# A change to a kernel

A Trainium2 kernel in raw Bass. Each change is traced through the code before it is run; then its result is given, and at the end why.

## The inputs

From the reference program:

~~~python
D_MODEL = 1024
BATCH = 1
SEQ = 512
DEPTH = 2
HEAD_DIM = 64
N_HEADS_TOTAL = D_MODEL // HEAD_DIM
N_HEADS_SB = N_HEADS_TOTAL // 4
N_HEADS_MOBA = N_HEADS_TOTAL // 2
N_GROUPS_GMLP = N_HEADS_TOTAL - N_HEADS_SB - N_HEADS_MOBA
W_SB = N_HEADS_SB * HEAD_DIM
W_MOBA = N_HEADS_MOBA * HEAD_DIM
W_GMLP = N_GROUPS_GMLP * HEAD_DIM
D_MIX = W_SB + W_MOBA + W_GMLP
IN_COLS = 3 * W_SB + 3 * W_MOBA + 2 * W_GMLP
SB_Q_BLOCK = 128
MOBA_BLOCK = 256
MOBA_TOPK = 3
MOBA_Q_CHUNK = 16
GMLP_CHUNK = 128
ROPE_THETA = 500000.0
ROT_DIM = HEAD_DIM // 4
N_EXPERT_GROUPS = 4
EXPERTS_PER_GROUP = 8
N_EXPERTS = N_EXPERT_GROUPS * EXPERTS_PER_GROUP
D_EXPERT = D_MODEL // 2
MOE_TOP_K = 2
MOE_BLOCK = 256
NORM_EPS = 1e-6
OUT_SCALE = (2 * DEPTH) ** -0.5
kernel_name = "hybrid_stickbreak_moba_gmlp_hmoe"
~~~

The reference program's inputs, by name, type and shape:

~~~text
x: float32 [1, 512, 1024]
positions: int32 [1, 512]
w_in: float32 [2, 1024, 2816]
w_out: float32 [2, 1024, 1024]
g_mix_norm: float32 [2, 1024]
g_head_norm: float32 [2, 16, 64]
g_gmlp_vnorm: float32 [2, 4, 64]
w_spatial: float32 [2, 4, 128, 128]
b_spatial: float32 [2, 4, 128]
g_ffn_norm: float32 [2, 1024]
w_router_group: float32 [2, 1024, 4]
w_router_expert: float32 [2, 1024, 32]
w_expert_gate: float32 [2, 32, 1024, 512]
w_expert_up: float32 [2, 32, 1024, 512]
w_expert_down: float32 [2, 32, 512, 1024]
g_final: float32 [1024]
~~~

## The kernel

This version passes the check below. Parts that the changes do not touch are left out, as marked.

~~~python
import contextlib
import numpy as np
import concourse.bass as bass
from concourse import mybir
F32 = mybir.dt.float32
F32R = mybir.dt.float32r
I32 = mybir.dt.int32
U32 = mybir.dt.uint32
ACT = mybir.ActivationFunctionType
ALU = mybir.AluOpType
AX = mybir.AxisListType
P = 128
DEPTH, SEQ, D = 2, 512, 1024
NT = SEQ // P
KD = D // P
# ... lines 16 to 26 stand in the diff
TM_GROUPS = ((768, 512, 2), (256, 512, 2), (0, 256, 1))
TM_CHUNKS = 5
QK_CHUNKS = 6
OUT_CHUNKS = 4
MIX_CHUNKS = TM_CHUNKS + QK_CHUNKS + OUT_CHUNKS
MIX_UNITS = 2 * MIX_CHUNKS
QK_UNIT = 2 * TM_CHUNKS
OUT_UNIT = QK_UNIT + 2 * QK_CHUNKS
RAW_SLOTS = 6
NE, NG, EPG = 32, 4, 8
FE = D // 2
KF = FE // P
ROWS_T = 96
MORE = (2 * SEQ - 2) // ROWS_T
# ... lines 41 to 45 left out
C_IDENT, C_ROT, C_NEG, C_TRI8, C_ONE8, C_LOW, C_BEFORE, C_ONES = (P * n for n in range(8))
# ... lines 47 to 50 left out
C_COLS = C_LIMIT + MAX_R - 1
# ... lines 52 to 54 left out
NR = NG + NE
# ... lines 56 to 58 left out
def build(nc, x_d, pos_d, mix_d, lay_d, gv_d, gffn_d, wg_d, wu_d, wd_d, gfin_d, const_d, out_d):
# ... lines 60 to 64 left out
    with contextlib.ExitStack() as ctx:
        def sb(name, shape, dt=F32):
            return ctx.enter_context(nc.sbuf_tensor(name, shape, dt))
        def sem(name):
            return ctx.enter_context(nc.semaphore(name))
        X = sb("X", [P, NT, D])
        ROWS = sb("ROWS", [P, NT, D])
        HT_HI = sb("HT_HI", [P, KD, SEQ], F32R)
        HT_LO = sb("HT_LO", [P, KD, SEQ], F32R)
        TM = sb("TM", [P, NT, TM_CHUNKS * 256])
        RAW = sb("RAW", [P, RAW_SLOTS, CHUNK])
        W_HI = sb("W_HI", [P, W_SLOTS, UNIT], F32R)
# ... lines 77 to 84 stand in the diff
        C = sb("C", [P, C_COLS])
        WR_HI = sb("WR_HI", [P, KD, NR], F32R)
# ... lines 87 to 99 stand in the diff
        YB = TM[0:ROWS_T, 1, 0:D]
        SIL = TM[0:ROWS_T, 2, 0:FE]
        ACTED = TM[0:ROWS_T, 2, FE:2 * FE]
        XT_HI = HT_HI[:, 0:2, :].rearrange("p a n -> p (a n)")[:, 0:KD * ROWS_T].rearrange("p (k t) -> p k t", k=KD)
        XT_LO = HT_LO[:, 0:2, :].rearrange("p a n -> p (a n)")[:, 0:KD * ROWS_T].rearrange("p (k t) -> p k t", k=KD)
        AT_HI = HT_HI[:, 2, 0:KF * ROWS_T].rearrange("p (k t) -> p k t", k=KF)
        AT_LO = HT_LO[:, 2, 0:KF * ROWS_T].rearrange("p (k t) -> p k t", k=KF)
        GATHER = RAW[:, 0:4, :].rearrange("p a (b d) -> p (a b) d", d=D)
        IDENT = C[:, C_IDENT:C_IDENT + P]
        XT_PS = PS[:, 4:6, 0:KD * ROWS_T // 2].rearrange("p b (k t) -> p b k t", t=ROWS_T)
        AT_PS = PS[:, 6, 0:KF * ROWS_T].rearrange("p (k t) -> p k t", k=KF)
        def two(x):
            return x.rearrange("p (b k) t -> p b k t", b=2)
        first = sem("lay_loaded")
        lay_loaded = first
        raw_in = [sem(f"raw_in{s}") for s in range(RAW_SLOTS)]
        grow_in = sem("grow_in")
        hi_done, lo_done, mm_done = sem("hi_done"), sem("lo_done"), sem("mm_done")
        ss_done, ms_done, rstd_done = sem("ss_done"), sem("ms_done"), sem("rstd_done")
        sq_done, sq_used = sem("sq_done"), sem("sq_used")
        root_done = sem("root_done")
        rows_done, tr_done, ht_hi, ht_lo = sem("rows_done"), sem("tr_done"), sem("ht_hi"), sem("ht_lo")
        tm_out = sem("tm_out")
        gelu_done, gv_ready, spatial_done, spatial_out = (
# ... lines 124 to 133 stand in the diff
        dve_ss = sem("dve_ss")
        gexp_in, gexp, ranks_in, ranks, slots, table = (
            sem("gexp_in"), sem("gexp"), sem("ranks_in"), sem("ranks"), sem("slots"), sem("table"))
        scattered = sem("scattered")
        xs_in, xs_t, xt_ready = sem("xs_in"), sem("xs_t"), sem("xt_ready")
        sil_done, act_done, at_t, at_hi, at_lo, xt_hi = (
            sem("sil_done"), sem("act_done"), sem("at_t"), sem("at_hi"), sem("at_lo"), sem("xt_hi"))
        y_copied, y_stored = sem("y_copied"), sem("y_stored")
        act_own, dve_own = sem("act_own"), sem("dve_own")
        last = sem("layer_sems_end")
        zeroed = sem("zeroed")
        scatter_in = sem("scatter_in")
        gather_in = [sem(f"gather_in{i}") for i in range(NT)]
        consts_in, setup, out_stored, gfin_in = sem("consts_in"), sem("setup"), sem("out_stored"), sem("gfin_in")
        fin_ss, fin_ms, fin_rstd, fin_rows = sem("fin_ss"), sem("fin_ms"), sem("fin_rstd"), sem("fin_rows")
        zero_count = []
        class Own:
            def __init__(self, eng, s):
                self.eng, self.s, self.base, self.n = eng, s, 0, 0
            def __call__(self, ins):
                self.n += 1
                ins.then_inc(self.s, 1)
                self.eng.wait_ge(self.s, self.base + self.n)
            def at(self, start, i, per):
                self.base, self.n = start + i * per, 0
        def product3(pe, out, a_hi, a_lo, b_hi, b_lo, start, stop):
            pe.matmul(out, a_hi, b_hi, start=start, stop=False)
            pe.matmul(out, a_hi, b_lo, start=False, stop=False)
            return pe.matmul(out, a_lo, b_hi, start=False, stop=stop)
        with nc.Block() as block:
            @block.sync
            def _(sp):
                sp.dma_start(A[:, 0, :].bitcast(I32), pos_d.partition_broadcast(P)).then_inc(consts_in, 16)
                sp.dma_start(C[:], const_d).then_inc(consts_in, 16)
                sp.dma_start(X[:], x_d.rearrange("(i p) d -> p i d", p=P)).then_inc(consts_in, 16)
# ... lines 169 to 174 left out
            def _(dve):
                n = [1]
                def own(ins):
                    n[0] += 1
                    ins.then_inc(setup, 1)
                    dve.wait_ge(setup, n[0])
# ... lines 181 to 199 left out
        with nc.Fori(0, DEPTH) as l:
            with nc.Block() as block:
                @block.sync
                def _(sp):
# ... lines 204 to 206 left out
                    fill = 4 * P
# ... lines 208 to 275 left out
                            tile(t, expert_of(t - NE), expert_of(t - NE - 1), expert_of(t - NE + 1))
                        last_tile(TILES - 1, expert_of(MORE - 1), expert_of(MORE - 2))
                        sp.wait_ge(xs_in, 16 * (TILES + 1))
                    sp.wait_ge(xs_in, 16 * (NE + 1))
                @block.gpsimd
                def _(pool):
                    def root(n, cols):
                        pool.wait_ge(ms_done, 2 * n - 1 if n == 1 else 4)
# ... lines 284 to 298 stand in the diff
                    pool.wait_ge(slots, 1)
                    for s in range(2):
                        for i in range(NT):
                            pool.indirect_dma_start(
                                out=xs_d, out_offset=bass.IndirectOffsetOnAxis(SLOT[:, s, i:i + 1], 0),
                                in_=ROWS[:, i, :], in_offset=None).then_inc(scatter_in, 16)
                    pool.wait_ge(y_stored, 16 * (NE + 1))
                    pool.wait_ge(table, 1)
# ... lines 307 to 315 left out
                def _(act):
                    own = Own(act, act_own)
                    def copy(out, in_, **kw):
                        return act.activation(out, in_, ACT.Copy, **kw)
                    def split_hi(u):
                        c = u // 2
                        act.wait_ge(raw_in[c % RAW_SLOTS], 16 * (c // RAW_SLOTS + 1))
                        if u >= W_SLOTS:
                            act.wait_ge(mm_done, u - W_SLOTS + 1)
                        copy(W_HI[:, u % W_SLOTS, :], RAW[:, c % RAW_SLOTS, UNIT * (u % 2):UNIT * (u % 2 + 1)]) \
                            .then_inc(hi_done, 1)
# ... lines 327 to 333 left out
                    def transposed_hi(s, gains):
                        for k in range(KD):
                            act.wait_ge(tr_done, KD * s + k + 1)
                            kw = {} if gains is None else {"scale": LP[:, gains + k:gains + k + 1]}
                            copy(HT_HI[:, k, :], PS[:, k % 2, :], **kw).then_inc(ht_hi, 1)
# ... lines 339 to 341 left out
                    for u in range(2):
                        split_hi(u)
                    transposed_hi(0, L_GMIX)
                    for u in range(2, 4):
                        split_hi(u)
                    u = 0
                    for g, (col, width, chunks) in enumerate(TM_GROUPS):
                        for _ in range(2 * chunks):
                            split_hi(u + W_SLOTS)
                            u += 1
                        b = 4 * (g % 2)
                        act.wait_ge(mm_done, u)
                        copy(TM[:, :, col:col + width], PS[:, b:b + NT, 0:width]).then_inc(tm_out, 1)
                        if g == 0:
                            act.wait_ge(tm_out, 1)
                            act.activation(TM[:, :, 768:1280], TM[:, :, 768:1280], ACT.Gelu_apprx_tanh) \
# ... lines 358 to 410 stand in the diff
                        act.activation(A[:, 2 * (i % 2):2 * (i % 2) + 2, :].rearrange("p a n -> p (a n)"), ROWS[:, i, :],
                                       ACT.Square).then_inc(sq_done, 1)
                    roots(3, NT * N_HEADS)
                    transposed_hi(1, L_GHEAD)
                    for u in range(MIX_UNITS - W_SLOTS, MIX_UNITS):
                        split_hi(u)
                    act.wait_ge(x_added, 2)
                    squares()
                    copy(WR_HI[:], LP[:, L_WR:L_COLS].rearrange("p (k n) -> p k n", n=NR)).then_inc(wr_hi, 1)
                    def split_own(t, u):
                        c = MIX_CHUNKS + u // 2
                        act.wait_ge(raw_in[c % RAW_SLOTS], 16 * (t + (c // RAW_SLOTS + 1)))
                        act.wait_ge(mm_done, t * OWN_UNITS + (MIX_UNITS + u - W_SLOTS + 1))
                        copy(W_HI[:, (MIX_UNITS + u) % W_SLOTS, :],
# ... lines 425 to 427 left out
                    act.activation(A[:, 0, 0:NT * NG], A[:, 0, 0:NT * NG], ACT.Exp).then_inc(gexp, 1)
                    act.wait_ge(gexp_in, 2)
                    act.activation(GATE[:, 1, :], GATE[:, 1, :], ACT.Exp).then_inc(gexp, 1)
                    act.sem_inc(y_stored, 16)
                    def rows_hi(t):
                        act.wait_ge(xs_t, t + 1)
                        copy(two(XT_HI), XT_PS).then_inc(xt_hi, 1)
                    def silu(t):
                        act.wait_ge(mm_done, t * OWN_UNITS + MIX_UNITS)
                        act.activation(SIL, PS[0:ROWS_T, 0, :], ACT.Silu).then_inc(sil_done, 1)
                    def store(t, down):
                        act.wait_ge(mm_done, down)
                        act.wait_ge(y_stored, 16 * t + 16)
                        copy(YB, PS[0:ROWS_T, 2:4, :].rearrange("p a n -> p (a n)")).then_inc(y_copied, 1)
                        act.wait_ge(y_copied, t + 1)
                        act.dma_start(ys_d[bass.ds(t * ROWS_T, ROWS_T), :], YB).then_inc(y_stored, 16)
                    def act_hi(t):
                        act.wait_ge(at_t, t + 1)
                        copy(AT_HI, AT_PS).then_inc(at_hi, 1)
# ... lines 447 to 458 left out
                    def first_tile(t):
# ... lines 460 to 465 left out
                        act.wait_ge(mm_done, t * OWN_UNITS + MIX_UNITS + 4)
                        act.activation(SIL, PS[0:ROWS_T, 0, :], ACT.Silu).then_inc(sil_done, 1)
                        act.wait_ge(mm_done, t * OWN_UNITS + MIX_UNITS + 8)
# ... lines 469 to 489 left out
                def _(dve):
                    own = Own(dve, dve_own)
                    tt, ts, stt = dve.tensor_tensor, dve.tensor_scalar, dve.scalar_tensor_tensor
                    def split_lo(u):
                        dve.wait_ge(hi_done, u + 1)
                        tt(W_LO[:, u % W_SLOTS, :], RAW[:, u // 2 % RAW_SLOTS, UNIT * (u % 2):UNIT * (u % 2 + 1)],
                           W_HI[:, u % W_SLOTS, :].bitcast(F32), ALU.subtract).then_inc(lo_done, 1)
                    def squares(n):
                        for i in range(NT // 2, NT):
                            dve.tensor_tensor_reduce(out=ROWS[:, i, :], in0=X[:, i, :], in1=X[:, i, :], scale=1.0,
                                                     scalar=0.0, op0=ALU.mult, op1=ALU.add,
                                                     accum_out=SS[:, i:i + 1]).then_inc(dve_ss, 1)
                        dve.wait_ge(dve_ss, 2 * n)
                        dve.wait_ge(ss_done, 2 * n)
                    def mean(cols, count):
                        ts(SS[:, 0:cols], SS[:, 0:cols], 1.0 / count, EPS, ALU.mult, ALU.add).then_inc(ms_done, 1)
# ... lines 506 to 524 left out
                    for i in range(NT):
                        ts(ROWS[:, i, :], X[:, i, :], SS[:, i:i + 1], None, ALU.mult).then_inc(rows_done, 1)
                    for u in range(2):
                        split_lo(u)
                    transposed_lo(0, L_GMIX)
                    for u in range(2, 8):
                        split_lo(u)
                    dve.wait_ge(gelu_done, 1)
                    V = heads_of(TM[:, :, 1024:1280])
                    sq = B[:, :, 0:256]
                    own(tt(sq, TM[:, :, 1024:1280], TM[:, :, 1024:1280], ALU.mult))
                    own(dve.tensor_reduce(SS[:, 0:NT * H_GMLP].rearrange("p (i g) -> p i g", i=NT), heads_of(sq), AX.X,
                                          ALU.add))
                    mean(NT * H_GMLP, HD)
                    inverse_root(1, NT * H_GMLP)
                    own(tt(V, V, SS[:, 0:NT * H_GMLP].rearrange("p (i g) -> p i g", i=NT).unsqueeze(3)
                           .broadcast_to([P, NT, H_GMLP, HD]), ALU.mult))
                    own(tt(TM[:, :, 1024:1280], TM[:, :, 1024:1280], GV[:].unsqueeze(1).broadcast_to([P, NT, 256]),
                           ALU.mult))
# ... lines 544 to 611 stand in the diff
                                          A[:, 2 * (i % 2):2 * (i % 2) + 2, :].rearrange("p a (g d) -> p (a g) d", d=HD),
                                          AX.X, ALU.add).then_inc(sq_used, 1)
                    dve.wait_ge(sq_used, NT)
                    mean(NT * N_HEADS, HD)
                    inverse_root(2, NT * N_HEADS)
                    for i in range(NT):
                        r4 = ROWS[:, i, :].rearrange("p (g d) -> p g d", d=HD)
                        tt(r4, r4, SS[:, N_HEADS * i:N_HEADS * (i + 1)].unsqueeze(2).broadcast_to([P, N_HEADS, HD]),
                           ALU.mult).then_inc(rows_done, 1)
                    transposed_lo(1, L_GHEAD)
                    for half in range(2):
                        if half == 0:
                            for u in range(MIX_UNITS - W_SLOTS, MIX_UNITS):
                                split_lo(u)
                        dve.wait_ge(mm_done, OUT_UNIT + 4 * (half + 1))
                        xq = X[:, :, 512 * half:512 * (half + 1)]
                        tt(xq, xq, PS[:, 4 * half:4 * half + NT, :], ALU.add).then_inc(x_added, 1)
# ... lines 629 to 633 left out
                    for i in range(NT):
                        stt(ROWS[:, i, :], X[:, i, :], SS[:, i:i + 1], GROW[:], ALU.mult, ALU.mult).then_inc(rows_done, 1)
# ... lines 636 to 655 left out
                    tt(GE, G4, bc(MAXG, NG), ALU.subtract).then_inc(gexp_in, 1)
# ... lines 657 to 672 left out
                    tt(MB, M1, M2, ALU.add).then_inc(ranks_in, 1)
                    tt(GATE[:, 1, :], TOP2, TOP1, ALU.subtract).then_inc(gexp_in, 1)
# ... lines 675 to 721 left out
                    def acted(t, up):
                        dve.wait_ge(mm_done, up)
                        dve.wait_ge(sil_done, t + 1)
                        tt(ACTED, SIL, PS[0:ROWS_T, 1, :], ALU.mult).then_inc(act_done, 1)
                    def acted_lo(t):
                        dve.wait_ge(at_hi, t + 1)
                        tt(AT_LO, AT_PS, AT_HI.bitcast(F32), ALU.subtract).then_inc(at_lo, 1)
# ... lines 729 to 769 left out
                def _(pe):
                    def transpose_rows(s):
                        pe.wait_ge(rows_done, NT * (s + 1))
                        for k in range(KD):
                            if k >= 2:
                                pe.wait_ge(ht_lo, KD * s + k - 1)
                            for i in range(NT):
                                ins = pe.transpose(PS[:, k % 2, P * i:P * (i + 1)],
                                                   ROWS[:, i, :].rearrange("p (m k) -> p m k", k=KD)[:, :, k], IDENT)
                            ins.then_inc(tr_done, 1)
                    def by_tokens(u0, width, chunks, bank):
                        ks = KD // (2 * chunks)
                        for n in range(2 * chunks):
                            slot = (u0 + n) % W_SLOTS
                            pe.wait_ge(lo_done, u0 + n + 1)
                            w_hi = W_HI[:, slot, :].rearrange("p (k n) -> p k n", n=width)
                            w_lo = W_LO[:, slot, :].rearrange("p (k n) -> p k n", n=width)
                            for i in range(NT):
                                tokens = slice(P * i, P * (i + 1))
                                for kk in range(ks):
                                    k = ks * n + kk
                                    ins = product3(pe, PS[:, bank + i, 0:width], HT_HI[:, k, tokens], HT_LO[:, k, tokens],
# ... lines 792 to 812 stand in the diff
                    u = 0
                    for g, (_, width, chunks) in enumerate(TM_GROUPS):
                        if g == 2:
                            pe.wait_ge(tm_out, 1)
                        by_tokens(u, width, chunks, 4 * (g % 2))
                        u += 2 * chunks
                    pe.wait_ge(tm_out, len(TM_GROUPS))
                    project(0, 0)
                    project(0, 1)
                    pe.wait_ge(gv_ready, 1)
                    for g in range(H_GMLP):
                        if g >= 2:
                            pe.wait_ge(spatial_out, g - 1)
# ... lines 826 to 895 stand in the diff
                        by_tokens(OUT_UNIT + 4 * half, 512, 2, 4 * half)
                    pe.wait_ge(x_added, 2)
                    transpose_rows(2)
                    pe.wait_ge(ht_lo, 3 * KD)
                    pe.wait_ge(wr_lo, 1)
                    for i in range(NT):
                        for k in range(KD):
                            ins = product3(pe, PS[:, 2, 64 * i:64 * i + NR], HT_HI[:, k, P * i:P * (i + 1)],
                                           HT_LO[:, k, P * i:P * (i + 1)], WR_HI[:, k, :], WR_LO[:, k, :], k == 0,
                                           k == KD - 1)
                    ins.then_inc(logits, 1)
                    pe.wait_ge(ranks_in, 1)
                    chosen = [B[:, 1, 256 + NE * i:256 + NE * (i + 1)] for i in range(NT)]
# ... lines 909 to 914 left out
                    for b in range(NT):
                        ins = pe.matmul(PS[:, 3, NE * NT:NE * (NT + 1)], C[:, C_ONES:C_ONES + P], chosen[b],
                                        start=(b == 0), stop=(b == NT - 1))
                    ins.then_inc(ranks, 1)
                    def transpose_tile(t):
                        pe.wait_ge(xs_in, 16 * (t + 1))
                        pe.wait_ge(xt_ready, t)
                        for k in range(KD):
                            ins = pe.transpose(XT_PS[:, k // 4, k % 4, :],
                                               XS.rearrange("p (m k) -> p m k", k=KD)[:, :, k],
                                               C[0:ROWS_T, C_IDENT:C_IDENT + ROWS_T])
                        ins.then_inc(xs_t, 1)
                    def parts(t, u, n):
                        pe.wait_ge(lo_done, t * OWN_UNITS + (MIX_UNITS + u + 1))
# ... lines 929 to 931 left out
                    def gate_or_up(t, u0, bank):
                        for u in range(4):
                            w_hi, w_lo = parts(t, u0 + u, FE)
                            for kk in range(2):
                                k = 2 * u + kk
                                ins = product3(pe, PS[0:ROWS_T, bank, :], XT_HI[:, k, :], XT_LO[:, k, :],
                                               w_hi[:, kk, :], w_lo[:, kk, :], k == 0, k == KD - 1)
                            ins.then_inc(mm_done, 1)
                    def down(t, u0, n):
                        pe.wait_ge(at_lo, n + 1)
                        for k in range(KF):
                            w_hi, w_lo = parts(t, u0 + k, D)
                            for half in range(2):
                                cols = slice(512 * half, 512 * (half + 1))
                                ins = product3(pe, PS[0:ROWS_T, 2 + half, :], AT_HI[:, k, :], AT_LO[:, k, :],
                                               w_hi[:, 0, cols], w_lo[:, 0, cols], k == 0, k == KF - 1)
                            ins.then_inc(mm_done, 1)
                    def transpose_acted(t):
                        pe.wait_ge(act_done, t + 1)
                        for k in range(KF):
                            ins = pe.transpose(AT_PS[:, k, :], ACTED.rearrange("p (m k) -> p m k", k=KF)[:, :, k],
                                               C[0:ROWS_T, C_IDENT:C_IDENT + ROWS_T])
                        ins.then_inc(at_t, 1)
# ... lines 955 to 1031 left out
def kernel(x, positions, w_in, w_out, g_mix_norm, g_head_norm, g_gmlp_vnorm, w_spatial, b_spatial, g_ffn_norm,
# ... lines 1033 to 1043 left out
    for q, k in ((qa, ka), (qb, kb)):
        for c in range(q.shape[-1] // P):
            pair = np.stack([q[..., P * c:P * (c + 1)], k[..., P * c:P * (c + 1)]], axis=2)
# ... lines 1047 to 1073 left out
    ins = [nc.dram_tensor(n, a.shape, mybir.dt.from_np(a.dtype), kind="ExternalInput").ap() for n, a in arrays.items()]
# ... lines 1075 to 1078 left out
~~~

## The check

Each version is built for the chip and then run in the instruction-level simulator with its race detector on. The run must end, and the outputs must be finite and agree with the reference within bounds. A version can fail by a data race, a semaphore race, a deadlock, NaN or inf, wrong values, a read of memory that it has not written, or a refusal by the build. The simulator fills memory that was never written with NaN and refuses most reads of bytes that still belong to an earlier tile. The race detector takes semaphore waits and drains, with what follows from them, as order. Queue order serves between TensorE's matmuls and transposes, except in the row-tile case below; on another engine it does not order a compute instruction's write after an earlier compute instruction's read, whatever the distance. It also counts as data races, when nothing orders them, two engines on one PSUM bank and 32-partition quadrant, reads included; two matmuls from different row tiles of one tiling mode into one bank and quadrant; and two Pool instructions in which different Q7 cores both read or both write the same 16 partitions, the cores being counted from each operand's start partition. A wait on an engine's compute instruction covers its earlier compute instructions. Most reads of SBUF or PSUM bytes last written under another tensor's name are refused, padding included.

## Change 1, to the kernel above

~~~diff
--- before.py
+++ after.py
@@ -16,11 +16,14 @@
 HD = 64
 N_HEADS = D // HD
 H_SB, H_MOBA, H_GMLP = 4, 8, 4
+H_SOFT = H_SB + H_MOBA
 ROT = HD // 4
 THETA = 500000.0
 EPS = 1e-6
 SCALE = HD ** -0.5
 NEG = -1e30
+AT = {4: 0, 3: 4 * P, 1: 7 * P, 2: 8 * P}
+SCORES = 10 * P
 CHUNK = 2048
 UNIT = CHUNK // 2
 W_SLOTS = 4
@@ -77,8 +80,8 @@
         W_LO = sb("W_LO", [P, W_SLOTS, UNIT], F32R)
         ROPE = sb("ROPE", [P, 2, SEQ])
         QK = sb("QK", [P, 2, SEQ])
-        A = sb("A", [P, NT, SEQ])
-        B = sb("B", [P, NT, SEQ])
+        HEAD_A = sb("HEAD_A", [P, 2, SCORES])
+        HEAD_B = sb("HEAD_B", [P, 2, SCORES])
         LP = sb("LP", [P, L_COLS])
         GV = sb("GV", [P, H_GMLP * HD])
         GROW = sb("GROW", [P, D])
@@ -87,13 +90,17 @@
         WR_LO = sb("WR_LO", [P, KD, NR], F32R)
         ROOT = sb("ROOT", [P, 2, NT * N_HEADS])
         SS = sb("SS", [P, NT * N_HEADS])
-        MINUS_HALF = sb("MINUS_HALF", [P, NT * N_HEADS])
-        NMAX = sb("NMAX", [P, 2, NT])
-        RSUM = sb("RSUM", [P, 2, NT])
+        MINUS_HALF = sb("MINUS_HALF", [P, NT])
+        NMAX = sb("NMAX", [P, 4, NT])
+        RSUM = sb("RSUM", [P, 4, NT])
         SLOT = sb("SLOT", [P, 2, NT], U32)
         GATE = sb("GATE", [P, 2, NT])
         TILE_TAB = sb("TILE_TAB", [1, MORE + 1], I32)
         PS = ctx.enter_context(nc.psum_tensor("PS", [P, 8, 512], F32))
+        A = HEAD_A[:].rearrange("p a n -> p (a n)")[:, 0:NT * SEQ].rearrange("p (i n) -> p i n", i=NT)
+        B = HEAD_B[:].rearrange("p a n -> p (a n)")[:, 0:NT * SEQ].rearrange("p (i n) -> p i n", i=NT)
+        SET_BANKS = [PS[:, b:b + 3, :].rearrange("p b n -> p (b n)")[:, 0:SCORES] for b in (2, 5)]
+        VALUES_OUT = [PS[:, 1, c:c + NT * HD].rearrange("p (i d) -> p i d", d=HD) for c in (0, 256)]
         QK_OF = [QK, TM[:, 0:2, 768:1280]]
         QK_RAW = TM[:, 2:4, 768:1280]
         XS = TM[0:ROWS_T, 0, 0:D]
@@ -124,10 +131,10 @@
             sem("gelu_done"), sem("gv_ready"), sem("spatial_done"), sem("spatial_out"))
         qk_out, rot_done, qk_ready = sem("qk_out"), sem("rot_done"), sem("qk_ready")
         exp_tables = "natural_log_exp_and_others"
-        sb_z, sb_abs, sb_ln, sb_sum, sb_masked, sb_r, sb_w, sb_wm = (
-            sem("sb_z"), sem("sb_abs"), sem("sb_ln"), sem("sb_sum"), sem("sb_masked"), sem("sb_r"), sem("sb_w"),
-            sem("sb_wm"))
-        mo_z, mo_max, mo_p, mo_t, mo_pt = sem("mo_z"), sem("mo_max"), sem("mo_p"), sem("mo_t"), sem("mo_pt")
+        scores_done, rot_read = sem("scores_done"), sem("rot_read")
+        sb_abs, sb_ln, sb_sum, sb_masked, sb_r, sb_w, sb_wm = (
+            sem("sb_abs"), sem("sb_ln"), sem("sb_sum"), sem("sb_masked"), sem("sb_r"), sem("sb_w"), sem("sb_wm"))
+        mo_max, mo_p, mo_t, mo_pt = sem("mo_max"), sem("mo_p"), sem("mo_t"), sem("mo_pt")
         av_done, head_out = sem("av_done"), sem("head_out")
         x_added = sem("x_added")
         wr_hi, wr_lo, logits = sem("wr_hi"), sem("wr_lo"), sem("logits")
@@ -284,15 +291,19 @@
                         pool.tensor_tensor(SS[:, 0:cols], SS[:, 0:cols], MINUS_HALF[:, 0:cols], ALU.pow) \
                             .then_inc(rstd_done, 1)
                     root(1, NT)
-                    for h in range(H_SB):
-                        for n, j in enumerate(reversed(range(NT))):
-                            pool.wait_ge(sb_sum, NT * h + n + 1)
-                            pool.affine_select(out=A[:, j, 0:P], in_=A[:, j, 0:P], compare_op=ALU.is_gt, fill=0.0,
-                                               base=0, pattern=[[1, P]], channel_multiplier=-1).then_inc(sb_masked, 1)
-                        for n, j in enumerate(reversed(range(NT))):
-                            pool.wait_ge(sb_w, NT * h + n + 1)
-                            pool.affine_select(out=B[:, j, 0:P], in_=B[:, j, 0:P], compare_op=ALU.is_gt, fill=0.0,
-                                               base=0, pattern=[[1, P]], channel_multiplier=-1).then_inc(sb_wm, 1)
+                    def mask(x, done):
+                        for n in range(1, NT + 1):
+                            ins = pool.affine_select(out=x[:, AT[n]:AT[n] + P], in_=x[:, AT[n]:AT[n] + P],
+                                                     compare_op=ALU.is_gt, fill=0.0, base=0, pattern=[[1, P]],
+                                                     channel_multiplier=-1)
+                        ins.then_inc(done, 1)
+                    for h in range(H_SB + 1):
+                        if h:
+                            pool.wait_ge(sb_w, h)
+                            mask(HEAD_B[:, (h - 1) % 2, :], sb_wm)
+                        if h < H_SB:
+                            pool.wait_ge(sb_sum, h + 1)
+                            mask(HEAD_A[:, h % 2, :], sb_masked)
                     root(2, NT)
                     pool.wait_ge(rows_done, 3 * NT)
                     pool.wait_ge(zeroed, 16 * len(zero_count))
@@ -358,53 +369,51 @@
                                 .then_inc(gelu_done, 1)
                             roots(2, NT * H_GMLP)
                             act.preload_act_table_set(exp_tables)
+                    def projected(pair, q):
+                        u = QK_UNIT + 2 * pair + q
+                        act.wait_ge(mm_done, u + 1)
+                        if pair == 1:
+                            act.wait_ge(spatial_out, H_GMLP)
+                            copy(QK_OF[1][:, q, :], PS[:, q, :]).then_inc(qk_out, 1)
+                        else:
+                            if pair > 2:
+                                act.wait_ge(qk_ready, 2 * (pair - 3) + q + 1)
+                            copy(QK_RAW[:, q, :], PS[:, 0, :]).then_inc(qk_out, 1)
+                        split_hi(u + W_SLOTS)
+                    def prepare(g):
+                        z, b = SET_BANKS[g % 2], HEAD_B[:, g % 2, :]
+                        if g < H_SB:
+                            act.wait_ge(scores_done, g + 1)
+                            act.activation(b, z, ACT.Abs, scale=SCALE).then_inc(sb_abs, 1)
+                            act.wait_ge(sb_abs, g + 1)
+                            own(act.activation(b, b, ACT.Exp, scale=-1.0))
+                            act.activation(b, b, ACT.Ln, bias=1.0).then_inc(sb_ln, 1)
+                        elif g < H_SOFT:
+                            act.wait_ge(mo_max, g - H_SB + 1)
+                            for i in range(NT):
+                                tile = slice(AT[i + 1], AT[i + 1] + P * (i + 1))
+                                ins = act.activation(HEAD_A[:, g % 2, tile], z[:, tile], ACT.Exp,
+                                                     bias=NMAX[:, 2 + g % 2, i:i + 1], scale=SCALE,
+                                                     accum_out=RSUM[:, 2 + g % 2, i:i + 1])
+                            ins.then_inc(mo_p, 1)
                     act.wait_ge(mm_done, QK_UNIT + 2)
                     copy(QK_OF[0][:], PS[:, 0:2, :]).then_inc(qk_out, 1)
-                    split_hi(QK_UNIT + W_SLOTS)
-                    split_hi(QK_UNIT + W_SLOTS + 1)
-                    def next_pair(pair, q):
-                        if pair == QK_CHUNKS - 1:
-                            return
-                        u = QK_UNIT + 2 * pair + 2 + q
-                        act.wait_ge(mm_done, u + 1)
-                        if pair == 0 and q == 0:
-                            act.wait_ge(spatial_out, H_GMLP)
-                        dest = QK_OF[1] if pair == 0 else QK_RAW
-                        if pair >= 2:
-                            act.wait_ge(qk_ready, 2 * (pair - 1))
-                        copy(dest[:, q, :], PS[:, q, :]).then_inc(qk_out, 1)
-                        if u + W_SLOTS < MIX_UNITS - W_SLOTS:
-                            split_hi(u + W_SLOTS)
-                    for h in range(H_SB):
-                        if h:
-                            act.wait_ge(av_done, h)
-                        else:
-                            act.wait_ge(gv_ready, 1)
-                        for n, j in enumerate(reversed(range(NT))):
-                            w = SEQ - P * j
-                            act.wait_ge(sb_z, NT * h + n + 1)
-                            act.activation(B[:, j, 0:w], PS[:, 2 + j, 0:w], ACT.Abs, scale=SCALE).then_inc(sb_abs, 1)
-                        for n, j in enumerate(reversed(range(NT))):
-                            w = SEQ - P * j
-                            act.wait_ge(sb_abs, NT * h + n + 1)
-                            own(act.activation(B[:, j, 0:w], B[:, j, 0:w], ACT.Exp, scale=-1.0))
-                            act.activation(B[:, j, 0:w], B[:, j, 0:w], ACT.Ln, bias=1.0).then_inc(sb_ln, 1)
-                        next_pair(h // 2, h % 2)
-                        for n, j in enumerate(reversed(range(NT))):
-                            w = SEQ - P * j
-                            act.wait_ge(sb_r, NT * h + n + 1)
-                            act.wait_ge(sb_sum, NT * h + n + 1)
-                            act.activation(B[:, j, 0:w], PS[:, 2 + j, 0:w], ACT.Exp, scale=SCALE).then_inc(sb_w, 1)
-                    for n in range(H_MOBA):
-                        act.wait_ge(mo_max, n + 1)
-                        act.wait_ge(av_done, n + H_SB)
-                        for i in range(NT):
-                            w = P * (i + 1)
-                            act.activation(A[:, i, 0:w], PS[:, 2 + i, 0:w], ACT.Exp, bias=NMAX[:, 1, i:i + 1],
-                                           scale=SCALE, accum_out=RSUM[:, 0, i:i + 1]).then_inc(mo_p, 1)
-                        next_pair(2 + n // 2, n % 2)
-                    act.wait_ge(av_done, H_SB + H_MOBA)
-                    act.wait_ge(head_out, H_SB + H_MOBA)
+                    for u in range(2):
+                        split_hi(QK_UNIT + W_SLOTS + u)
+                    act.wait_ge(gv_ready, 1)
+                    prepare(0)
+                    projected(1, 0)
+                    projected(1, 1)
+                    for g in range(H_SOFT):
+                        if g < H_SB:
+                            act.wait_ge(sb_r, g + 1)
+                            act.activation(HEAD_B[:, g % 2, :], SET_BANKS[g % 2], ACT.Exp, scale=SCALE) \
+                               .then_inc(sb_w, 1)
+                        prepare(g + 1)
+                        if g // 2 + 2 < QK_CHUNKS:
+                            projected(g // 2 + 2, g % 2)
+                    act.wait_ge(av_done, H_SOFT)
+                    act.wait_ge(head_out, H_SOFT)
                     for i in range(NT):
                         if i >= 2:
                             act.wait_ge(sq_used, i - 1)
@@ -544,68 +553,58 @@
                     WS = LP[:, L_WS:L_WR].rearrange("p (g t) -> p g t", g=H_GMLP)
                     tt(WS, WS, C[:, C_LOW:C_LOW + P].unsqueeze(1).broadcast_to([P, H_GMLP, P]), ALU.mult) \
                         .then_inc(gv_ready, 1)
-                    for u in range(8, QK_UNIT + W_SLOTS + 1):
+                    for u in range(8, QK_UNIT + W_SLOTS + 2):
                         split_lo(u)
-                    split_lo(QK_UNIT + W_SLOTS + 1)
                     for g in range(H_GMLP):
                         dve.wait_ge(spatial_done, g + 1)
                         stt(ROWS[:, :, HD * (12 + g):HD * (13 + g)],
                             PS[:, 6 + g % 2, 0:NT * HD].rearrange("p (i d) -> p i d", d=HD),
                             LP[:, L_BS + g:L_BS + g + 1], TM[:, :, 768 + HD * g:768 + HD * (g + 1)], ALU.add,
                             ALU.mult).then_inc(spatial_out, 1)
-                    def next_pair(pair, q):
-                        if pair == QK_CHUNKS - 1:
-                            return
-                        u = QK_UNIT + 2 * pair + 2 + q
-                        if u + W_SLOTS < MIX_UNITS - W_SLOTS:
-                            split_lo(u + W_SLOTS)
                     def rotate(pair, q):
                         x, y = QK_RAW[:, q, :], QK_OF[pair % 2][:, q, :]
                         dve.wait_ge(rot_done, 2 * (pair - 2) + q + 1)
-                        own(tt(y, PS[:, q, :], ROPE[:, 1, :], ALU.mult))
                         own(tt(x, x, ROPE[:, 0, :], ALU.mult))
+                        tt(y, PS[:, 0, :], ROPE[:, 1, :], ALU.mult).then_inc(rot_read, 1)
+                        dve.wait_ge(rot_read, 2 * (pair - 2) + q + 1)
                         tt(y, y, x, ALU.add).then_inc(qk_ready, 1)
-                    for h in range(H_SB):
-                        if h:
-                            dve.wait_ge(av_done, h)
-                        for n, j in enumerate(reversed(range(NT))):
-                            w = SEQ - P * j
-                            dve.wait_ge(sb_abs, NT * h + n + 1)
-                            own(ts(A[:, j, 0:w], PS[:, 2 + j, 0:w], SCALE, 0.0, ALU.mult, ALU.max))
-                        for n, j in enumerate(reversed(range(NT))):
-                            w = SEQ - P * j
-                            dve.wait_ge(sb_ln, NT * h + n + 1)
-                            tt(A[:, j, 0:w], A[:, j, 0:w], B[:, j, 0:w], ALU.add).then_inc(sb_sum, 1)
-                        next_pair(h // 2, h % 2)
-                        dve.wait_ge(av_done, h + 1)
-                        dve.tensor_copy(ROWS[:, :, HD * h:HD * (h + 1)],
-                                        PS[:, 6 + h % 2, 0:NT * HD].rearrange("p (i d) -> p i d", d=HD)) \
-                            .then_inc(head_out, 1)
-                    rotate(2, 0)
-                    rotate(2, 1)
-                    for n in range(H_MOBA):
-                        pair = 2 + n // 2
-                        dve.wait_ge(mo_z, n + 1)
-                        for i in range(NT):
-                            ins = dve.tensor_reduce(NMAX[:, 0, i:i + 1], PS[:, 2 + i, 0:P * (i + 1)], AX.X, ALU.max,
-                                                    negate=True)
-                        own(ins)
-                        ts(NMAX[:, 1, :], NMAX[:, 0, :], SCALE, None, ALU.mult).then_inc(mo_max, 1)
-                        if n % 2 and pair < QK_CHUNKS - 1:
-                            rotate(pair + 1, 0)
-                        dve.wait_ge(av_done, n + H_SB)
-                        next_pair(pair, n % 2)
-                        for i in range(NT):
-                            dve.wait_ge(mo_t, NT * n + i + 1)
-                            dve.tensor_copy(B[:, i, 0:P * (i + 1)], PS[:, 2 + i, 0:P * (i + 1)]).then_inc(mo_pt, 1)
-                        dve.wait_ge(mo_p, NT * n + NT)
-                        own(dve.reciprocal(RSUM[:, 1, :], RSUM[:, 0, :]))
-                        dve.wait_ge(av_done, n + H_SB + 1)
-                        tt(ROWS[:, :, HD * (n + H_SB):HD * (n + H_SB + 1)],
-                           PS[:, 6 + n % 2, 0:NT * HD].rearrange("p (i d) -> p i d", d=HD),
-                           RSUM[:, 1, :].unsqueeze(2).broadcast_to([P, NT, HD]), ALU.mult).then_inc(head_out, 1)
-                        if n % 2 and pair < QK_CHUNKS - 1:
-                            rotate(pair + 1, 1)
+                    def prepare(g):
+                        z, a, b = SET_BANKS[g % 2], HEAD_A[:, g % 2, :], HEAD_B[:, g % 2, :]
+                        if g == H_SOFT:
+                            return
+                        if g < H_SB:
+                            dve.wait_ge(sb_abs, g + 1)
+                            own(ts(a, z, SCALE, 0.0, ALU.mult, ALU.max))
+                            dve.wait_ge(sb_ln, g + 1)
+                            tt(a, a, b, ALU.add).then_inc(sb_sum, 1)
+                        else:
+                            dve.wait_ge(scores_done, g + 1)
+                            for i in range(NT):
+                                ins = dve.tensor_reduce(NMAX[:, g % 2, i:i + 1], z[:, AT[i + 1]:AT[i + 1] + P * (i + 1)],
+                                                        AX.X, ALU.max, negate=True)
+                            own(ins)
+                            ts(NMAX[:, 2 + g % 2, :], NMAX[:, g % 2, :], SCALE, None, ALU.mult).then_inc(mo_max, 1)
+                    prepare(0)
+                    for u in range(2):
+                        split_lo(QK_UNIT + W_SLOTS + 2 + u)
+                    for g in range(H_SOFT):
+                        if g >= 1 and (g - 1) // 2 + 2 < QK_CHUNKS:
+                            rotate((g - 1) // 2 + 2, (g - 1) % 2)
+                        if g >= H_SB:
+                            dve.wait_ge(mo_t, g - H_SB + 1)
+                            dve.tensor_copy(HEAD_B[:, g % 2, :], SET_BANKS[g % 2]).then_inc(mo_pt, 1)
+                        prepare(g + 1)
+                        if g // 2 + 2 < QK_CHUNKS:
+                            split_lo(QK_UNIT + 4 + g + W_SLOTS)
+                        heads_out = ROWS[:, :, HD * g:HD * (g + 1)]
+                        if g >= H_SB:
+                            own(dve.reciprocal(RSUM[:, g % 2, :], RSUM[:, 2 + g % 2, :]))
+                        dve.wait_ge(av_done, g + 1)
+                        if g < H_SB:
+                            dve.tensor_copy(heads_out, VALUES_OUT[g % 2]).then_inc(head_out, 1)
+                        else:
+                            tt(heads_out, VALUES_OUT[g % 2], RSUM[:, g % 2, :].unsqueeze(2).broadcast_to([P, NT, HD]),
+                               ALU.mult).then_inc(head_out, 1)
                     for i in range(NT):
                         dve.wait_ge(sq_done, i + 1)
                         dve.tensor_reduce(SS[:, N_HEADS * i:N_HEADS * (i + 1)],
@@ -792,21 +791,23 @@
                                                    w_hi[:, kk, :], w_lo[:, kk, :], k == 0, k == KD - 1)
                             ins.then_inc(mm_done, 1)
                     def project(pair, q):
-                        if pair == QK_CHUNKS:
-                            return
                         u = QK_UNIT + 2 * pair + q
+                        if pair == 1:
+                            pe.wait_ge(qk_out, 1)
+                        elif pair == 2 and q == 0:
+                            pe.wait_ge(qk_out, 2)
+                        elif pair >= 2:
+                            pe.wait_ge(rot_read, 2 * (pair - 2) + q)
                         pe.wait_ge(lo_done, u + 1)
                         w_hi = W_HI[:, u % W_SLOTS, :].rearrange("p (k n) -> p k n", k=KD)
                         w_lo = W_LO[:, u % W_SLOTS, :].rearrange("p (k n) -> p k n", k=KD)
                         for k in range(KD):
-                            ins = product3(pe, PS[:, q, :], w_hi[:, k, :], w_lo[:, k, :], HT_HI[:, k, :], HT_LO[:, k, :],
-                                           k == 0, k == KD - 1)
+                            ins = product3(pe, PS[:, q if pair < 2 else 0, :], w_hi[:, k, :], w_lo[:, k, :],
+                                           HT_HI[:, k, :], HT_LO[:, k, :], k == 0, k == KD - 1)
                         ins.then_inc(mm_done, 1)
                     def rotated(pair, q):
-                        if pair == QK_CHUNKS:
-                            return
-                        pe.wait_ge(qk_out, 1 + 2 * (pair - 1) + q + 1)
-                        pe.matmul(PS[:, q, :], C[:, C_ROT:C_ROT + P], QK_RAW[:, q, :], start=True, stop=True) \
+                        pe.wait_ge(qk_out, 2 * pair + q)
+                        pe.matmul(PS[:, 0, :], C[:, C_ROT:C_ROT + P], QK_RAW[:, q, :], start=True, stop=True) \
                             .then_inc(rot_done, 1)
                     transpose_rows(0)
                     pe.wait_ge(ht_lo, KD)
@@ -826,70 +827,67 @@
                         pe.matmul(PS[:, 6 + g % 2, 0:NT * HD], LP[:, L_WS + P * g:L_WS + P * (g + 1)],
                                   TM[:, :, 1024 + HD * g:1024 + HD * (g + 1)], start=True, stop=True) \
                             .then_inc(spatial_done, 1)
-                    for h in range(H_SB):
-                        pair, hh = h // 2, h % 2
-                        part = slice(HD * hh, HD * (hh + 1))
-                        q_t, k_t = QK_OF[pair][:, 0, :], QK_OF[pair][:, 1, :]
-                        pe.wait_ge(qk_out, 1 if h < 2 else 3)
-                        if h:
-                            pe.wait_ge(sb_w, NT * h)
-                        for j in reversed(range(NT)):
-                            pe.matmul(PS[:, 2 + j, 0:SEQ - P * j], k_t[part, P * j:P * (j + 1)], q_t[part, P * j:SEQ],
-                                      start=True, stop=True).then_inc(sb_z, 1)
-                        project(pair + 1, hh)
-                        for n, j in enumerate(reversed(range(NT))):
-                            pe.wait_ge(sb_masked, NT * h + n + 1)
-                            for jj in reversed(range(j + 1, NT)):
-                                pe.matmul(PS[:, 2 + j, P * (jj - j):SEQ - P * j], C[:, C_ONE8:C_ONE8 + P],
-                                          A[:, jj, 0:SEQ - P * jj], start=False, stop=False, skip_group_check=True)
-                            pe.matmul(PS[:, 2 + j, 0:SEQ - P * j], C[:, C_TRI8:C_TRI8 + P], A[:, j, 0:SEQ - P * j],
-                                      start=False, stop=True, skip_group_check=True).then_inc(sb_r, 1)
-                        if h == 3:
-                            rotated(2, 0)
-                        if h < 2:
+                    def scores(g):
+                        pair, z = g // 2, SET_BANKS[g % 2]
+                        part = slice(HD * (g % 2), HD * (g % 2 + 1))
+                        q_t, k_t = QK_OF[pair % 2][part, 0, :], QK_OF[pair % 2][part, 1, :]
+                        if pair < 2:
+                            pe.wait_ge(qk_out, (1, 3)[pair])
+                        else:
+                            pe.wait_ge(qk_ready, 2 * (pair - 1))
+                        for n in range(1, NT + 1):
+                            if g < H_SB:
+                                j = NT - n
+                                ins = pe.matmul(z[:, AT[n]:AT[n] + P * n], k_t[:, P * j:P * (j + 1)], q_t[:, P * j:SEQ],
+                                                start=(n != 3), stop=True, skip_group_check=(n == 3))
+                            else:
+                                i = n - 1
+                                q, own_keys = q_t[:, P * i:P * (i + 1)], z[:, AT[n] + P * i:AT[n] + P * (i + 1)]
+                                if i:
+                                    pe.matmul(z[:, AT[n]:AT[n] + P * i], q, k_t[:, 0:P * i], start=True, stop=True)
+                                pe.matmul(own_keys, q, k_t[:, P * i:P * (i + 1)], start=True, stop=False)
+                                ins = pe.matmul(own_keys, IDENT, C[:, C_NEG:C_NEG + P], start=False, stop=True)
+                        ins.then_inc(scores_done, 1)
+                    scores(0)
+                    project(1, 0)
+                    project(1, 1)
+                    for g in range(H_SOFT):
+                        z, a, b = SET_BANKS[g % 2], HEAD_A[:, g % 2, :], HEAD_B[:, g % 2, :]
+                        if g < H_SB:
+                            pe.wait_ge(sb_masked, g + 1)
+                            for n in range(1, NT + 1):
+                                for m in range(1, n):
+                                    pe.matmul(z[:, AT[n] + P * (n - m):AT[n] + P * n], C[:, C_ONE8:C_ONE8 + P],
+                                              a[:, AT[m]:AT[m] + P * m], start=False, stop=False, skip_group_check=True)
+                                ins = pe.matmul(z[:, AT[n]:AT[n] + P * n], C[:, C_TRI8:C_TRI8 + P],
+                                                a[:, AT[n]:AT[n] + P * n], start=False, stop=True, skip_group_check=True)
+                            ins.then_inc(sb_r, 1)
+                        else:
+                            pe.wait_ge(mo_p, g - H_SB + 1)
+                            for n in range(1, NT + 1):
+                                for c in range(AT[n], AT[n] + P * n, P):
+                                    ins = pe.transpose(z[:, c:c + P], a[:, c:c + P], IDENT)
+                            ins.then_inc(mo_t, 1)
+                        if g == 0:
                             pe.wait_ge(spatial_out, H_GMLP)
+                        if g + 1 < H_SOFT:
+                            scores(g + 1)
+                        if g // 2 + 2 < QK_CHUNKS:
+                            project(g // 2 + 2, g % 2)
+                        if g:
+                            pe.wait_ge(head_out, g)
                         else:
-                            pe.wait_ge(head_out, h - 1)
-                        pe.wait_ge(sb_wm, NT * (h + 1))
+                            pe.wait_ge(qk_out, 3)
+                        pe.wait_ge(*((sb_wm, g + 1) if g < H_SB else (mo_pt, g - H_SB + 1)))
                         for i in range(NT):
                             for j in range(i + 1):
-                                ins = pe.matmul(PS[:, 6 + hh, HD * i:HD * (i + 1)], B[:, j, P * (i - j):P * (i - j + 1)],
-                                                TM[:, j, HD * h:HD * (h + 1)], start=(j == 0), stop=(j == i))
+                                c = AT[NT - j] + P * (i - j) if g < H_SB else AT[i + 1] + P * j
+                                ins = pe.matmul(VALUES_OUT[g % 2][:, i, :], b[:, c:c + P],
+                                                TM[:, j, HD * g:HD * (g + 1)], start=(j == 0), stop=(j == i))
                         ins.then_inc(av_done, 1)
-                    rotated(2, 1)
-                    pe.wait_ge(sb_w, NT * H_SB)
-                    for n in range(H_MOBA):
-                        pair, hh = 2 + n // 2, n % 2
-                        part = slice(HD * hh, HD * (hh + 1))
-                        q_t, k_t = QK_OF[pair % 2][:, 0, :], QK_OF[pair % 2][:, 1, :]
-                        pe.wait_ge(qk_ready, 2 * (n // 2) + 2)
-                        for i in range(NT):
-                            q = q_t[part, P * i:P * (i + 1)]
-                            if i:
-                                pe.matmul(PS[:, 2 + i, 0:P * i], q, k_t[part, 0:P * i], start=True, stop=True)
-                            own_keys = PS[:, 2 + i, P * i:P * (i + 1)]
-                            pe.matmul(own_keys, q, k_t[part, P * i:P * (i + 1)], start=True, stop=False)
-                            ins = pe.matmul(own_keys, IDENT, C[:, C_NEG:C_NEG + P], start=False, stop=True)
-                        ins.then_inc(mo_z, 1)
-                        if hh and pair < QK_CHUNKS - 1:
-                            rotated(pair + 1, 0)
-                        project(pair + 1, hh)
-                        for i in range(NT):
-                            pe.wait_ge(mo_p, NT * n + i + 1)
-                            for j in range(i + 1):
-                                ins = pe.transpose(PS[:, 2 + i, P * j:P * (j + 1)], A[:, i, P * j:P * (j + 1)], IDENT)
-                            ins.then_inc(mo_t, 1)
-                        pe.wait_ge(head_out, n + H_SB - 1)
-                        for i in range(NT):
-                            pe.wait_ge(mo_pt, NT * n + i + 1)
-                            for j in range(i + 1):
-                                ins = pe.matmul(PS[:, 6 + hh, HD * i:HD * (i + 1)], B[:, i, P * j:P * (j + 1)],
-                                                TM[:, j, HD * (n + H_SB):HD * (n + H_SB + 1)], start=(j == 0),
-                                                stop=(j == i))
-                        ins.then_inc(av_done, 1)
-                        if hh and pair < QK_CHUNKS - 1:
-                            rotated(pair + 1, 1)
-                    pe.wait_ge(head_out, H_SB + H_MOBA)
+                        if g // 2 + 2 < QK_CHUNKS:
+                            rotated(g // 2 + 2, g % 2)
+                    pe.wait_ge(head_out, H_SOFT)
                     transpose_rows(1)
                     pe.wait_ge(ht_lo, 2 * KD)
                     for half in range(2):
~~~

### Trace

1. Hunks in order.
 - Constants: `H_SOFT` = 12; `AT = {4: 0, 3: 512, 1: 896, 2: 1024}`; `SCORES` = 1280.
 - SBUF: `A`, `B` become views of `HEAD_A`, `HEAD_B` [128, 2, 1280]; `MINUS_HALF` shrinks to [P, 4]; `NMAX`, `RSUM` grow to [P, 4, NT]. `SET_BANKS` are banks 2–4 and 5–7; `VALUES_OUT` is bank 1, columns 0 and 256.
 - Semaphores: `sb_z`, `mo_z` go; `scores_done`, `rot_read` come.
 - Pool: masks run once per head.
 - ACT, DVE, PE: the head loops are rewritten; projections from pair 2 on use bank 0.

2. Space and layout. The old A and B hold 2048 floats each; the new ones hold 2560 each. Growth is 2 × 2048 bytes = 4096 B, less 240 B for `MINUS_HALF` (64 to 4 floats), plus 64 B for `NMAX` and `RSUM`. The old total cannot be formed from the printed lines. In a set, n=4 fills 0–511 (one bank), n=3 512–895 and n=1 896–1023 (second bank), n=2 1024–1279 (third). No matmul output crosses a bank. `MINUS_HALF[:, 0:cols]` is used by Pool `root` with cols = NT only; head norms go through `inverse_root` and `roots`, whose bodies are left out, and the setup fill is unseen too.

3. Does `start=(n != 3)` give right sums in the shared bank? For stick-break order n=1,2,3,4: n=1 starts in the second bank, clearing its bits and setting columns 896–1023. n=3 with start false finds columns 512–895 clear and overwrites. The Trainium skill's PSUM page states this idiom for disjoint columns. Later sums with start=False accumulate on set bits in all three banks. For n=3, m=1 the target is AT[3]+256..+384, fed by A[896:1024]; m=2 targets +128..+384, width 256, fed by a[1024:1280]. These match key tiles j=1, 3 and 2. n=4 takes m=1 at 384–511, m=2 at 256–511 and m=3 at 128–511, which is right.

4. MoBA scores: n=1 starts and completes its accumulation first. n=2 uses its own bank; n=3 starts at 512 and clears the second bank's bits, while n=1's data remains and nothing more is added there. Within n=3, `z[512:768]` is started and stopped, then `own_keys` starts at 768 and accumulates NEG before another start. These transposes never accumulate. The group order is sound.

5. Scores for g+1 overwrite set (g+1)%2. For g=0 scores(1) writes banks 5–7. Spatial products used banks 6 and 7; `pe.wait_ge(spatial_out, H_GMLP)` precedes them. For scores(0), banks 2–4: TM group 2 used banks 0–3 and group 1 banks 4–7, with `tm_out` 3 awaited. For scores(2) at g=1, set 0's last readers are ACT's Exp to `sb_w` 1 and earlier DVE reads. PE at g=0 awaited `sb_wm` 1, which Pool raises after `sb_w` 1. For MoBA, `mo_pt` awaited at g-1 covers the DVE copy out of that set. ACT's MoBA exp was followed by `mo_p`. The set is free each time.

6. HEAD_A and HEAD_B reuse. DVE `prepare(2)` at g=1 writes a-set 0, whose PE reads ended at `sb_r` 1. DVE awaits `sb_abs` 3, raised after `scores_done` 3, after PE's earlier matmuls; a wait on an engine's compute instruction covers its earlier compute instructions. ACT's Abs into b-set 0 awaits `scores_done` 3, but the AV matmuls reading b-set 0 for head 0 are issued after scores(1) in g=0, before scores(2) in g=1, so they are covered. MoBA ACT writes HEAD_A set at `mo_max`, raised after `scores_done` and in-order transposes. DVE's copy into HEAD_B awaits `mo_t`, later than AV of g-2. For g=4 the HEAD_A writer was Pool's mask; PE waited `sb_masked`. The chain closes.

7. First writer of A and B per layer and leftovers: squares later write `A[:, 2*(i%2)...]`, awaiting `av_done` 12 and `head_out` 12. `sq = B[:, :, 0:256]` is DVE-written and read by `own`'d reduce before `prepare(0)`; ACT overwrites after `gv_ready` and DVE tt later. Names: all use tensors HEAD_A and HEAD_B, so views do not change the owner.

8. Pool mask: all four diagonal tiles start at AT[n], width 128. In-place consecutive affine selects touch disjoint columns, each core on its own partitions. Order: h=0 masks A0; h=1 waits `sb_w` 1, masks B0, then waits `sb_sum` 2, masks A1. ACT issues `sb_w` 1 then `prepare(1)`, and `sb_sum` 2 needs that, so no cycle. Does `sb_wm` on the last instruction cover the earlier three? A wait on an engine's compute instruction covers its earlier compute instructions. ACT's exp into HEAD_B rewrites b after DVE read it: `sb_r` follows `sb_masked`, which follows `sb_sum`. Closed.

9. Bank 0 and projections. Pair 0 writes banks 0, 1; copied as `qk_out` 1. Project(1,0), (1,1) await it; copies make `qk_out` 2, 3. Project(2,0) awaits 2. u for (2,0) = 14; ACT's copy then gives `qk_out` 4, and `rotated(2,0)` awaits 2·2+0 = 4. DVE raises `rot_read` 1, and project(2,1) awaits 0+1 = 1. Project(5,1) awaits 7, rotated(5,1) awaits `qk_out` 11; the total is 1+10 = 11. Last counts agree. Bank 1 for values: PE waits `qk_out` 3 at g=0, then `head_out` g. Bank 1 is thus never written while DVE reads.

10. QK buffers. Rotate(2,0) writes QK_OF[0][:,0] at DVE g=1, after `rot_done` 1. PE's `rotated(2,0)` follows scores(1), the last reader of pair 0. Rotate(3,0) at DVE g=3 writes QK_OF[1]; `rotated(3,0)` is issued at PE g=2, after scores(3). Rotate(4,0): PE g=4, after scores(5), the last reader of pair 2. QK_RAW q is reused for pair 3 after `qk_ready` 1, matching `2*(pair-3)+q+1`. Scores(4) at PE g=3 awaits `qk_ready` 2: rotate(2,1) at DVE g=2, requiring `rotated(2,1)` at PE g=1. Fine.

11. Deadlock walk, weights. ACT `split_hi(u+4)` after projection u: pair 1 gives u=12,13 → 16,17; g=0 gives 14 → 18; last u=21 → 25. OUT_UNIT = 22, and MIX_UNITS - W_SLOTS = 26; 26–29 follow later. DVE: `split_lo` to 15, then 16, 17, then 14+g+4 = 18..25. Project(2,0) at PE g=0 needs `lo_done` 15, satisfied by unit 14. ACT `projected(2,0)` sits after `prepare(1)`, needing `scores_done` 2, before project(2,0). DVE g=0: `prepare(1)`, split_lo(18), `av_done` 1. PE AV 0 needs `sb_wm` 1. No loop. At g=3, ACT `prepare(4)` needs `mo_max` 1; DVE raises it after `scores_done` 5 and rotate(3,0), whose `rot_done` 3 came from PE g=2. ACT's `projected(3,1)` follows. PE scores(5) at g=4 needs `qk_ready` 4: rotate(3,1) at DVE g=4 precedes `mo_t` 1, and PE issued `rotated(3,1)` at g=3. Its `qk_out` 7 needs `qk_ready` 2, already raised.

12. Does bank concurrency hold? ACT Abs and DVE ts both read z: DVE awaits `sb_abs`; ACT's final Exp awaits `sb_r`. MoBA ACT awaits `mo_max`. PE's AV in bank 1 faces only `head_out` readers; pair 1's bank 1 copy is awaited. Project(2,0) in bank 0 begins after `qk_out` 2. ACT's QK_RAW copy reads bank 0 before `rotated`. DVE's in-place x multiply awaits `rot_done`, after PE read x. Row tiles: scores alternate partitions 0–63 and 64–127, so K=64 matmuls of g and g+1 sit in different row tiles but different banks, and g to g+2 share a tile.

13. RSUM: ACT writes rows 2+g%2 before `mo_p`; DVE's reciprocal relies on `mo_t`, which follows `mo_p`. At g+2, ACT's `mo_max` wait follows that reciprocal in DVE order. NMAX row g%2 and 2+g%2 likewise. DVE rewriting NMAX row 2+g%2 for g+2 follows `scores_done`, after `mo_p` g. The final `scores` own_keys in MoBA use K=128 NEG after K=64 q products in one bank, as sequential TensorE writes of a 64-row and a 128-row tiling mode.

14. The forecast is a pass. The riskiest new access is n=3's matmul into the bank shared with n=1, closed by `start=(n != 3)` after n=1 clears the bits. The remaining doubt lies in unseen `inverse_root`, setup and the space total.

Verdict before the run: it passes the check (chance of passing: 77 in 100).

### Result

The version passed the check.

## Why change 1 passed

A near version failed with a data race:

~~~text
PsumBankConflict: PSUM bank conflict (core 0): Activation READ(PS) and the earlier DVE READ(PS) both use PSUM bank 2, partitions 0-31, and nothing orders them: the earlier instruction is DVE instruction #60 and engine Activation is only synchronized with DVE instructions through #57.
Prior Instruction I-1635 : DVE TensorScalarPtr wait:S[scores_done]>=1 out=[dt.float32@HEAD_A_set:[[2560, 128], [1, 1280]]] in=[dt.float32@PS_set+1024:[[4096, 128], [1, 1280]], 0.125, 0] op0=AluOpType.mult reverse0=False op1=AluOpType.max reverse1=False apply_transpose=False is_tensor_scalar_addr=False is_scalar_tensor_tensor=False is_tensor_tensor_scan=False negate_second_output=False  update:S[dve_own]++1
[cut]
~~~

From that version to this one:

~~~diff
--- before.py
+++ after.py
@@ -385,5 +385,6 @@
                         if g < H_SB:
                             act.wait_ge(scores_done, g + 1)
-                            own(act.activation(b, z, ACT.Abs, scale=SCALE))
+                            act.activation(b, z, ACT.Abs, scale=SCALE).then_inc(sb_abs, 1)
+                            act.wait_ge(sb_abs, g + 1)
                             own(act.activation(b, b, ACT.Exp, scale=-1.0))
                             act.activation(b, b, ACT.Ln, bias=1.0).then_inc(sb_ln, 1)
@@ -572,10 +573,11 @@
                         if g == H_SOFT:
                             return
-                        dve.wait_ge(scores_done, g + 1)
                         if g < H_SB:
+                            dve.wait_ge(sb_abs, g + 1)
                             own(ts(a, z, SCALE, 0.0, ALU.mult, ALU.max))
                             dve.wait_ge(sb_ln, g + 1)
                             tt(a, a, b, ALU.add).then_inc(sb_sum, 1)
                         else:
+                            dve.wait_ge(scores_done, g + 1)
                             for i in range(NT):
                                 ins = dve.tensor_reduce(NMAX[:, g % 2, i:i + 1], z[:, AT[i + 1]:AT[i + 1] + P * (i + 1)],
@@ -838,5 +840,5 @@
                                 j = NT - n
                                 ins = pe.matmul(z[:, AT[n]:AT[n] + P * n], k_t[:, P * j:P * (j + 1)], q_t[:, P * j:SEQ],
-                                                start=True, stop=True)
+                                                start=(n != 3), stop=True, skip_group_check=(n == 3))
                             else:
                                 i = n - 1
~~~

The tightest place is the head's score set, which both ACT and DVE read. In the near version, ACT ran `own(act.activation(b, z, ACT.Abs, scale=SCALE))` after `act.wait_ge(scores_done, g + 1)`. DVE ran `own(ts(a, z, SCALE, 0.0, ALU.mult, ALU.max))` after the same count.

The message names the DVE side: a multiply and max that waits for `scores_done` >= 1, reads PS at +1024 (bank 2) and writes HEAD_A. That is `ts` for head 0. The ACT instruction is cut off; it is likely that head's Abs. Its other read of that head's score set, the weights Exp, waits for `sb_r`, which follows `sb_sum` through the mask; the copies in `projected` read banks 0 and 1 only.

The rule is the check's: two engines on one PSUM bank and quadrant need an order, reads included. The PSUM page says the same of the chip, where two such reads at the same time raise a collision and mostly return wrong data.

This version has Abs increment `sb_abs`, and DVE runs `dve.wait_ge(sb_abs, g + 1)` before `ts`. Abs itself follows `scores_done`, so the matmuls stay covered. Heads from `H_SB` on have no Abs: DVE reduces after `scores_done`, and ACT's Exp waits for `mo_max`, raised after the reduce. The chip behaviour of either version is not run.

The trace in hindsight. Step 12 decided it: "DVE awaits `sb_abs`" is the order the near version lacked. Step 14 instead named the n=3 matmul as riskiest. The last hunk from the near version does change that matmul's `start`, which decides whether PSUM bits are cleared and orders no engine, so it is a separate change that the message does not concern.

Step 11 is false where it says "PE scores(5) at g=4 needs `qk_ready` 4". Head 5 is in pair 2, so the wait is 2 * (2 - 1) = 2; the count of 4 belongs to `scores(6)`, issued at g=5. No deadlock follows, since `rotate(3, 1)` raises 4 during DVE's g=4.

Step 2 left the space total open because the old total cannot be formed from the printed lines, and the smaller `MINUS_HALF` because the setup and `inverse_root` are left out. The pass settles both for the build and the simulator.

To carry over. When a change gives two engines whole-set reads of the same PSUM banks, check for a wait between the two reads themselves; a shared wait on the producing matmul orders neither against the other.
